# A change to a kernel

A Trainium2 kernel in Tile. Each change is traced through the code before it is run; then its result is given, and at the end why.

## The inputs

From the reference program:

~~~python
D_MODEL = 2048
BATCH = 1
SEQ = 256
DEPTH = 2
CHUNK = 64
PE_DIM = 256
EPS = 1e-6
RNN_WIDTH = 2048
RNN_BLOCKS = 16
RNN_BLOCK = 128
CONV_WIDTH = 4
LRU_C = 8.0
ATT_HEADS = 16
HEAD_DIM = 128
KV_HEADS = 4
ATT_WIDTH = 2048
KV_WIDTH = 512
IDX_HEADS = 16
IDX_DIM = 64
TOPK_MAX = 256
Q_BLOCK = 128
N_BUCKETS = 32
MAX_DISTANCE = 128
SG_CHUNK = 128
SG_GROUPS = 16
SG_GROUP = 128
SG_WIDTH = 2048
EVEN_SPLITS = (RNN_WIDTH, RNN_WIDTH, ATT_WIDTH, KV_WIDTH, KV_WIDTH, ATT_WIDTH, IDX_HEADS * IDX_DIM, IDX_DIM, IDX_HEADS)
EVEN_IN = 2 * RNN_WIDTH + 2 * ATT_WIDTH + 2 * KV_WIDTH + IDX_HEADS * IDX_DIM + IDX_DIM + IDX_HEADS
ODD_IN = 3 * SG_WIDTH
N_EVEN = (DEPTH + 1) // 2
N_ODD = DEPTH // 2
kernel_name = 'hybrid_rglru_dsa_sgu_trunk'
_first_inputs = setup_inputs
~~~

The reference program's inputs, by name, type and shape:

~~~text
x: float32 [1, 256, 2048]
p: float32 [2, 1, 256, 256]
norm_gain: float32 [2, 2048]
rel_bias: float32 [32, 16]
even_w_in: float32 [1, 2048, 10320]
conv_w: float32 [1, 4, 2048]
conv_b: float32 [1, 2048]
lru_w_r: float32 [1, 16, 128, 128]
lru_b_r: float32 [1, 16, 128]
lru_w_i: float32 [1, 16, 128, 128]
lru_b_i: float32 [1, 16, 128]
lru_lambda: float32 [1, 2048]
q_norm: float32 [1, 128]
k_norm: float32 [1, 128]
even_w_out: float32 [1, 4096, 2048]
odd_w_in: float32 [1, 2048, 6144]
sg_ln_g: float32 [1, 2048]
sg_ln_b: float32 [1, 2048]
sg_w_s: float32 [1, 16, 128, 128]
sg_b_s: float32 [1, 16, 128]
odd_w_out: float32 [1, 2048, 2048]
pe_w: float32 [2, 256, 2048]
pe_gate_norm: float32 [2, 2048]
pe_w_gate: float32 [2, 2048, 2048]
~~~

## The kernel

This version passes the check below. Parts that the changes do not touch are left out, as marked.

~~~python
from collections import deque
from contextlib import ExitStack
import concourse.bass as bass
import concourse.tile as tile
from concourse import mybir
from concourse._compat import with_exitstack
import concourse._compat as _compat
def _quiet(msg, *args, **kwargs):
    pass
_compat.warn_once_per_call_stack = _quiet
_compat.log.warn_once_per_call_stack = _quiet
bass.log.warn_once_per_call_stack = _quiet
F32 = mybir.dt.float32
F32R = mybir.dt.float32r
AF = mybir.ActivationFunctionType
OP = mybir.AluOpType
AX = mybir.AxisListType
PSUM = bass.MemoryType.PSUM
DRAM = bass.MemoryType.DRAM
T = 256
D = 2048
KT = 16
PAIRS = 8
H = 16
KV = 4
IH = 16
EPS = 1e-6
IDX_SCALE = (64 ** -0.5) * (16 ** -0.5)
NEG = -1e30
OUT_OF_RANGE = -3.0e38
TAKEN = -3.4e38
TAKEN_ABOVE = -3.39e38
GELU_C = 0.7978845608028654
GELU_A = 0.044715
C_NG = 0
C_PG = 32
C_CW = 64
C_CB = 128
C_BR = 144
C_BI = 160
C_LAM = 176
C_QN = 192
C_KN = 193
C_ALL = 194
N_BUCKET_COLS = 384
PAIRED = ('o',)
HALVES = ('g0', 'y', 'g1')
O_PAIRS = 2
LOADS_AHEAD = 5
AHEAD = 3
class Kept(list):
    pass
class Chunk:
    def __init__(self, ap, cols, mm, half=False):
        self.ap, self.cols, self.mm, self.half = ap, cols, mm, half
        self.prev = self.next = self.raw = self.hl = None
        self.spawn = []
    def follows(self, prev):
        self.prev = prev
        if prev is not None:
            prev.next = self
class Trunk:
    def __init__(self, ctx, tc, a):
        self.tc, self.nc, self.a = tc, tc.nc, a
        pool = lambda name, bufs, **k: ctx.enter_context(tc.tile_pool(name=name, bufs=bufs, **k))
        self.const = pool("const", 1)
        self.small = pool("small", 4)
        self.wraw = pool("wraw", 14)
        self.whl = pool("whl", 5)
        self.buf = pool("buf", 52)
        self.ps = pool("ps", 8, space=PSUM)
        self.dram = pool("dram", 1, space=DRAM)
        self.chunks = []
        self.bg = []
        self.n = 0
        self.done = set()
    def name(self, s):
        self.n += 1
        return f"{s}{self.n}"
    def t(self, shape=(128, 512), dt=F32, name="t"):
        return self.buf.tile(list(shape), dt, tag="b", name=self.name(name))
    def sm(self, shape, name="s"):
        return self.small.tile(shape, F32, tag="s" + "x".join(map(str, shape)), name=self.name(name))
    def kept(self, shape, name="c"):
        return self.const.tile(list(shape), F32, name=self.name(name))
    def pa(self, name="pa"):
        return self.ps.tile([128, 512], F32, tag="a", name=self.name(name))
    def pg(self, name="pg"):
        return self.ps.tile([128, 512], F32, tag="a", name=self.name(name))
    def spawn(self, gen, delay=0):
        self.bg.append([delay, gen])
    def advance(self):
        for e in list(self.bg):
            if e[0] > 0:
                e[0] -= 1
                continue
            try:
                step = next(e[1])
                e[0] = (step or 1) - 1
            except StopIteration:
                self.bg.remove(e)
    def until(self, *keys):
        while not all(k in self.done for k in keys):
            yield
    def wl(self):
        i = self.wnext
        self.wnext += 1
        return [self.a["w"][i, :, o:o + 1024] for o in (0, 1024)]
    def issue_load(self, j):
        c = self.chunks[j]
        if c.prev is None:
            c.raw = self.wraw.tile([128, 1024], F32, tag="raw", name=self.name("raw"))
            self.nc.sync.dma_start(c.raw[:, :c.cols], c.ap)
    def issue_split(self, j):
        nc = self.nc
        c = self.chunks[j]
        raw = c.raw[:, :c.cols]
        hi = self.whl.tile([128, 1024], F32R, tag="hi", name=self.name("hi"))
        lo = self.whl.tile([128, 1024], F32R, tag="lo", name=self.name("lo"))
        nc.scalar.activation(hi[:, :c.cols], raw, AF.Copy)
        self.last_lo = nc.vector.tensor_tensor(lo[:, :c.cols], raw, hi[:, :c.cols].bitcast(F32), op=OP.subtract)
        c.hl = (hi, lo)
        if c.next is not None:
            c.next.raw = c.raw
            nc.gpsimd.dma_start(c.raw, c.next.ap, accum_op=OP.add)
    def feed(self, j, ahead=AHEAD):
        while self.next_split < len(self.chunks) and self.next_split <= j + ahead:
            while self.next_load < len(self.chunks) and self.next_load <= self.next_split + LOADS_AHEAD:
                self.issue_load(self.next_load)
                self.next_load += 1
            self.issue_split(self.next_split)
            self.next_split += 1
    def unit(self, aps, acts, post, n=512, nk=KT, bank=None, order=None):
        st = {}
        bank = bank or self.pg
        order = order or list(range(nk // 2))
        def mm(c):
            def f(hi, lo):
                if c == order[0]:
                    st["ps"] = [bank(), bank()]
                xs = acts()
                for t in range(2):
                    ts = slice(t * 128, (t + 1) * 128)
                    ps = st["ps"][t][:, :n]
                    for k in range(2):
                        kt = c * 2 + k
                        xh, xl = xs[kt // 2]
                        wh, wl = hi[:, k * n:(k + 1) * n], lo[:, k * n:(k + 1) * n]
                        xh, xl = xh[:, kt % 2, ts], xl[:, kt % 2, ts]
                        self.nc.tensor.matmul(ps, xh, wh, start=(c == order[0] and k == 0), stop=False)
                        self.nc.tensor.matmul(ps, xh, wl, start=False, stop=False)
                        self.last_mm = self.nc.tensor.matmul(ps, xl, wh, start=False, stop=(c == order[-1] and k == 1))
                if c == order[-1]:
                    post(st["ps"])
            return f
        return [Chunk(aps[c], 2 * n, mm(c)) for c in order]
    def wunit(self, acts, post, order=None):
        return self.unit(sum((self.wl() for _ in range(4)), []), acts, post, order=order)
    def put(self, *lists):
        for x in lists:
            self.chunks += x
    def spair(self, p, acts, sums, post, order=(0, 1, 2, 3)):
        nc = self.nc
        blk = lambda b, c: self.a["w7"][p, b, c]
        st = {}
        x = lambda par, t: lambda j, i: acts()[j][i][:, par, t * 128:(t + 1) * 128]
        z = lambda n: lambda j, i: sums()[j][i][:, n]
        def first(b):
            if st.get(b) is None:
                st[b] = self.pg(b)
                return True
            return False
        def mm(b, a, c):
            def f(hi, lo):
                new = first(b)
                for k in range(2):
                    j = 2 * c + k
                    wh, wl = hi[:, k * 512:(k + 1) * 512], lo[:, k * 512:(k + 1) * 512]
                    ah, al = a(j, 0), a(j, 1)
                    nc.tensor.matmul(st[b], ah, wh, start=new and k == 0, stop=False, skip_group_check=True)
                    nc.tensor.matmul(st[b], al, wh, start=False, stop=False, skip_group_check=True)
                    self.last_mm = nc.tensor.matmul(st[b], ah, wl, start=False, stop=(c == order[3] and k == 1),
                                                    skip_group_check=True)
                if c == order[3]:
                    after[b].pop(0)()
            return f
        def z_p1():
            st["p1"] = self.t(name="p1")
            nc.scalar.activation(st["p1"], st["Z"], AF.Copy)
        def z_p2():
            st["c11"] = self.t(name="c11")
            nc.scalar.activation(st["c11"], st["Z"], AF.Copy)
        def v_p5():
            st["c22"] = self.t(name="c22")
            nc.vector.tensor_tensor(st["c22"], st["V"], st["p1"], op=OP.add)
        def u_p6():
            st["c12"] = self.t(name="c12")
            nc.vector.tensor_tensor(st["c12"], st["U"], st["p1"], op=OP.add)
        def v_p3():
            nc.vector.scalar_tensor_tensor(st["c12"], st["V"], -1.0, st["c12"], op0=OP.mult, op1=OP.subtract)
        def u_p7():
            nc.vector.scalar_tensor_tensor(st["c22"], st["U"], -1.0, st["c22"], op0=OP.mult, op1=OP.subtract)
            post[1](Kept([st["c12"], st["c22"]]))
        def u_p4():
            nc.vector.tensor_tensor(st["p1"], st["U"], st["p1"], op=OP.add)
            post[0](Kept([st["c11"], st["p1"]]))
        after = {"Z": [z_p1, z_p2], "V": [v_p5, v_p3], "U": [u_p6, u_p7, u_p4]}
        out, chains = [], {}
        for b, w, chain, a in (("Z", 0, 0, x(0, 0)), ("V", 1, 0, z(1)), ("Z", 2, 1, x(1, 0)), ("U", 3, 0, z(2)),
                               ("V", 3, 2, z(3)), ("U", 1, 2, z(0)), ("U", 2, 0, x(1, 1))):
            for i, c in enumerate(order):
                q = Chunk(blk(w, c), 1024, mm(b, a, c), half=i % 2 == 0)
                q.follows(chains.get((chain, c)))
                chains[chain, c] = q
                out.append(q)
        return out
    def half_pair(self, p, acts, sums, st, post):
        nc = self.nc
        x = lambda par, t: lambda j, i: acts()[j][i][:, par, t * 128:(t + 1) * 128]
        z = lambda n: lambda j, i: sums()[j][i][:, n]
        def mm(b, a, c, new, then):
            def f(hi, lo):
                if new and c == 0:
                    st[b] = self.pg(b)
                for k in range(2):
                    wh, wl = hi[:, k * 512:(k + 1) * 512], lo[:, k * 512:(k + 1) * 512]
                    ah, al = a(2 * c + k, 0), a(2 * c + k, 1)
                    nc.tensor.matmul(st[b], ah, wh, start=new and c == 0 and k == 0, stop=False, skip_group_check=True)
                    nc.tensor.matmul(st[b], al, wh, start=False, stop=False, skip_group_check=True)
                    self.last_mm = nc.tensor.matmul(st[b], ah, wl, start=False, stop=(c == 1 and k == 1),
                                                    skip_group_check=True)
                if c == 1:
                    then()
            return f
        def copy(o, b):
            def f():
                st[o] = self.t(name=o)
                nc.scalar.activation(st[o], st[b], AF.Copy)
            return f
        def add(o, b, q):
            def f():
                st[o] = self.t(name=o)
                nc.vector.tensor_tensor(st[o], st[b], st[q], op=OP.add)
            return f
        def neg(o, b):
            nc.vector.scalar_tensor_tensor(st[o], st[b], -1.0, st[o], op0=OP.mult, op1=OP.subtract)
        def p6():
            add("c12", "U", "c22")()
            neg("c12", "p3")
        def done(i, o0, o1):
            hs = st["h%d" % i]
            for h, o in zip(hs, (o0, o1)):
                nc.vector.tensor_tensor(h, h, st[o], op=OP.add)
            post[i](Kept(hs))
        def p7():
            neg("c22", "U")
            done(1, "c12", "c22")
        def p4():
            add("c21", "U", "p1")()
            done(0, "c11", "c21")
        out, chains = [], {}
        for b, w, chain, a, new, then in (
                ("Z", 0, 0, x(0, 0), True, copy("p1", "Z")), ("W", 3, 2, z(3), True, copy("p3", "W")),
                ("V", 1, 0, z(1), True, add("c22", "V", "p1")), ("Z", 2, 1, x(1, 0), False, copy("c11", "Z")),
                ("U", 3, 0, z(2), True, p6), ("U", 1, 2, z(0), False, p7), ("U", 2, 0, x(1, 1), False, p4)):
            for c in range(2):
                q = Chunk(self.a["w7h"][p, w, c], 1024, mm(b, a, c, new, then), half=c == 0)
                q.follows(chains.get((chain, c)))
                chains[chain, c] = q
                out.append(q)
        return out
    def half_stage(self, key, prev, acts, task, *args, before=None, lead=4, tail=3):
        pre = (lambda c: before(c)) if before else (lambda c: [])
        st = {}
        def rest(i):
            def f(ps):
                st["h%d" % i] = []
                for t in range(2):
                    h = self.t(name="h")
                    self.nc.scalar.activation(h, ps[t], AF.Copy)
                    st["h%d" % i].append(h)
            aps = [None] * 4 + self.wl() + self.wl()
            return self.unit(aps, acts, f, order=[4, 5, 6, 7])
        full = lambda c: pre(c) + self.wunit(acts, self.post(task, c, *args))
        cs = full(2) + rest(1) + rest(0) + full(3)
        ss = self.half_pair(HALVES.index(key), acts, lambda: self.ssum[key], st,
                            [self.post(task, c, *args) for c in (0, 1)])
        ss = ss[:10] + pre(1) + [None, None] + ss[10:12] + pre(0) + [None, None] + ss[12:]
        self.put(cs[:lead])
        cs = cs[lead:]
        n = len(ss) - ss.count(None)
        free = len(cs) - tail - ss.count(None)
        due = 0
        for q in ss:
            if q is None:
                self.chunks.append(cs.pop(0))
                continue
            self.chunks.append(q)
            due += free
            while due >= n:
                due -= n
                self.chunks.append(cs.pop(0))
        self.chunks += cs
    def zip(self, cs, pairs, tail=0, extra=((), ())):
        cs, ss = list(cs), []
        for i, p in enumerate(pairs):
            last = i + 1 == len(pairs)
            ss += p[0 if i == 0 else 4:20]
            ss += [None, *extra[0], *p[20:24], *extra[1]] if last and extra[0] else p[20:24]
            ss += ([None] * (2 if extra[1] else 3) if last else pairs[i + 1][:4]) + p[24:]
        n = len(ss) - ss.count(None)
        free = len(cs) - tail - ss.count(None)
        out, due = [], 0
        for q in ss:
            if q is None:
                out.append(cs.pop(0))
                continue
            out.append(q)
            due += free
            if due >= n:
                due -= n
                out.append(cs.pop(0))
        self.chunks += out + cs
    def sums(self, src, g):
        nc = self.nc
        xe = self.t([128, T], name="xe")
        nc.scalar.activation(xe, src[:, 0], AF.Copy, scale=g[0])
        a11, a21 = xe[:, 0:128], xe[:, 128:256]
        a12, a22 = src[:, 1, 0:128], src[:, 1, 128:256]
        s = self.t([128, 4, 128], name="s")
        nc.vector.scalar_tensor_tensor(s[:, 1], a22, g[1], a21, op0=OP.mult, op1=OP.subtract)
        nc.vector.tensor_tensor(s[:, 0], a11, a21, op=OP.subtract)
        nc.vector.scalar_tensor_tensor(s[:, 3], a12, g[1], a11, op0=OP.mult, op1=OP.subtract)
        nc.vector.scalar_tensor_tensor(s[:, 2], s[:, 1], -1.0, a11, op0=OP.mult, op1=OP.subtract)
        nc.vector.tensor_tensor(s[:, 3], s[:, 1], s[:, 3], op=OP.subtract)
        return s
    def split(self, src, gain=None, scale=None):
        nc = self.nc
        hi = self.t(src.shape, F32R, "xh")
        lo = self.t(src.shape, F32R, "xl")
        if gain is not None:
            for s in range(2):
                g = gain[:, s:s + 1]
                nc.scalar.activation(hi[:, s], src[:, s], AF.Copy, scale=g)
                nc.vector.scalar_tensor_tensor(lo[:, s], src[:, s], g, hi[:, s].bitcast(F32),
                                               op0=OP.mult, op1=OP.subtract)
        elif scale is not None:
            nc.scalar.activation(hi, src, AF.Copy, scale=scale)
            nc.vector.scalar_tensor_tensor(lo, src, scale, hi.bitcast(F32), op0=OP.mult, op1=OP.subtract)
        else:
            nc.scalar.activation(hi, src, AF.Copy)
            nc.vector.tensor_tensor(lo, src, hi.bitcast(F32), op=OP.subtract)
        return hi, lo
    def fm(self, a0, a1, name="fm"):
        pt = self.pa(name)
        with self.tc.issue_after(self.last_mm.ins):
            for k in range(2):
                for t, x in ((0, a0), (1, a1)):
                    self.nc.tensor.transpose(pt[:, k * T + t * 128:k * T + (t + 1) * 128],
                                             x[:, k * 128:(k + 1) * 128], self.ident)
        return pt.rearrange("p (a b) -> p a b", a=2)
    def rms(self, ss, key):
        nc = self.nc
        m = self.sm([128, 2])
        nc.vector.tensor_reduce(m, ss, axis=AX.X, op=OP.add)
        nc.vector.tensor_scalar(m, m, 1.0 / D, EPS, op0=OP.mult, op1=OP.add)
        r = self.kept([128, 4], "r" + key)
        nc.gpsimd.tensor_tensor(r[:, 0:2], m, self.mhalf[:, 0:2], op=OP.pow)
        nc.gpsimd.tensor_scalar(r[:, 2:4], r[:, 0:2], 0.5, None, op0=OP.mult)
        self.r[key] = r
        self.done.add("r" + key)
    def rt(self, key, t):
        return self.r[key][:, t:t + 1]
    def rth(self, key, t):
        return self.r[key][:, 2 + t:3 + t]
    def consts(self):
        nc, a = self.nc, self.a
        self.cols = self.kept([128, C_ALL], "cols")
        nc.sync.dma_start(self.cols, a["cols"])
        self.ident = self.kept([128, 128], "ident")
        nc.gpsimd.dma_start(self.ident, a["ident"])
        self.mhalf = self.kept([128, 8], "mhalf")
        nc.gpsimd.memset(self.mhalf, -0.5)
        warm = self.kept([128, 8], "warm")
        nc.scalar.activation(warm, self.mhalf, AF.Tanh)
        self.r = {}
    def bias_table(self):
        nc, a = self.nc, self.a
        rel = self.kept([32, H], "rel")
        nc.gpsimd.dma_start(rel, a["rel_bias"])
        oh = self.kept([32, N_BUCKET_COLS], "oh")
        nc.gpsimd.dma_start(oh, a["onehot"])
        yield 4
        ps = self.pa("bt")
        with self.tc.issue_after(self.last_mm.ins):
            nc.tensor.matmul(ps[:H, :N_BUCKET_COLS], rel, oh, start=True, stop=True)
        sb = self.kept([H, N_BUCKET_COLS], "bt")
        nc.scalar.activation(sb, ps[:H, :N_BUCKET_COLS], AF.Copy)
        bd = self.bias_d = self.dram.tile([H, 128, 512], F32, name="bias_d")
        yield
        nc.scalar.dma_start(bass.AP(tensor=bd.tensor, offset=bd.offset, ap=[[128 * 512, H], [513, 128], [1, 383]]),
                            sb[:, None, :383].to_broadcast([H, 128, 383]))
        self.done.add("bias")
    def lru_params(self):
        nc = self.nc
        lam = self.cols[:, C_LAM:C_LAM + 16]
        sm = lambda: self.kept([128, 16], "lp")
        ab, e, w, w2, acc, den = sm(), sm(), sm(), sm(), sm(), sm()
        self.sp2, self.spm4 = sm(), sm()
        self.hbr, self.hbi = sm(), sm()
        nc.vector.scalar_tensor_tensor(ab, lam, -1.0, lam, op0=OP.mult, op1=OP.max)
        nc.vector.tensor_scalar(self.hbr, self.cols[:, C_BR:C_BR + 16], 0.5, None, op0=OP.mult)
        nc.vector.tensor_scalar(self.hbi, self.cols[:, C_BI:C_BI + 16], 0.5, None, op0=OP.mult)
        nc.scalar.activation(e, ab, AF.Exp, scale=-1.0)
        nc.vector.tensor_scalar(den, e, 2.0, None, op0=OP.add)
# ... lines 416 to 515 left out
    def evac(self, ps, key, name):
        out = []
        for t in range(2):
            x = ps[t] if isinstance(ps, Kept) else self.t(name=name)
            self.nc.scalar.activation(x, ps[t], AF.Copy, scale=self.rt(key, t))
            out.append(x)
        return out
    def head_sums(self, xs, ss):
        sq = self.t([128, 128], name="sq")
        for t in range(2):
            for h in range(4):
                x = xs[t][:, h * 128:(h + 1) * 128]
                self.nc.vector.scalar_tensor_tensor(sq, x, 1.0, x, op0=OP.mult, op1=OP.mult, accum_out=ss[:, t, h:h + 1])
    def flat(self, x):
        return x.rearrange("p a b -> p (a b)")
# ... lines 531 to 556 left out
    def v_task(self, ps):
        self.v = self.evac(ps, "x", "v")
        self.done.add("v")
        yield
    def q_task(self, g, ps):
        nc = self.nc
        qs = self.evac(ps, "x", "q")
# ... lines 564 to 578 left out
        for p in range(2):
            self.spawn(self.head_pair(g, p, qT[p]), 0)
            yield 5
    def head_pair(self, g, p, qT):
# ... lines 583 to 600 left out
        yield
        parts = ((0, 256, 1), (256, 384, 0))
        mx = self.sm([128, 4])
        sm = self.sm([128, 4])
        for h in range(2):
            l = self.t([128, 384], name="L")
            for i, (c0, c1, t) in enumerate(parts):
                x = 2 * i + h
                nc.vector.scalar_tensor_tensor(l[:, c0:c1], lg[h][:, c0:c1], self.rq[g][:, t, 2 * p + h:2 * p + h + 1],
                                               bm[h][:, c0:c1], op0=OP.mult, op1=OP.add)
                nc.vector.tensor_reduce(mx[:, x:x + 1], l[:, c0:c1], axis=AX.X, op=OP.max, negate=True)
            L.append(l)
            yield
        for h in range(2):
            for i, (c0, c1, t) in enumerate(parts):
                x = 2 * i + h
                nc.scalar.activation(L[h][:, c0:c1], L[h][:, c0:c1], AF.Exp, bias=mx[:, x:x + 1],
# ... lines 618 to 633 left out
        for h in range(2):
# ... lines 635 to 637 left out
            nc.tensor.matmul(po[:, o1:o1 + 128], PT[h][:, 256:384], self.v[1][:, kv], start=False, stop=True)
        yield from self.until(f"gb{g}")
        y = self.t(name="yb")
        for h in range(2):
# ... lines 642 to 647 left out
        yield
        self.yb[2 * g + p] = self.split(self.fm(y[:, 0:T], y[:, T:2 * T], "ybt"))
        yield
    def gb_task(self, g, ps):
        nc = self.nc
        out = []
        for t in range(2):
            th = self.t(name="gb")
            nc.scalar.activation(th, ps[t], AF.Tanh, scale=self.rth("x", t))
            nc.vector.scalar_tensor_tensor(th, th, 1.0, ps[t], op0=OP.add, op1=OP.mult)
            out.append(th)
        self.sgb[g] = out
        self.done.add(f"gb{g}")
        yield
    def ga_task(self, c, ps):
        nc = self.nc
        xs = self.evac(ps, "x", "ga")
        out = []
        for t in range(2):
            th = self.t(name="th")
            nc.scalar.activation(th, ps[t], AF.Tanh, scale=self.rth("x", t))
            nc.vector.scalar_tensor_tensor(th, th, 1.0, xs[t], op0=OP.add, op1=OP.mult)
            out.append(th)
        yield
# ... lines 672 to 676 left out
    def xa_task(self, c, ps):
        nc = self.nc
        xs = self.evac(ps, "x", "xa")
        yield 2
        st = [None, None]
        for p in range(2):
            o = p * T
            xa = self.fm(xs[0][:, o:o + T], xs[1][:, o:o + T], "xat")
            yield from self.lru_gates(2 * c + p, xa, st, p)
        yield
        for a0, d, ti in st:
            nc.scalar.activation(d, d, AF.Sqrt)
        for a0, d, ti in st:
            nc.gpsimd.tensor_tensor(d, d, ti, op=OP.mult)
        yield 2
        for p, (a0, d, ti) in enumerate(st):
            j = 2 * c + p
            h = self.t([128, 2, T], name="hs")
            for s in range(2):
                nc.vector.tensor_tensor_scan(h[:, s], a0[:, s], d[:, s], 0.0, op0=OP.mult, op1=OP.add)
            yield from self.until(f"ga{j}")
            nc.vector.scalar_tensor_tensor(h, h, 0.5, self.sga.pop(j), op0=OP.mult, op1=OP.mult)
            yield
            self.ya[j] = self.split(h)
    def lru_gates(self, j, xa, st, p):
        nc = self.nc
        col = lambda c: self.cols[:, c:c + 1]
        w = self.t([128, 4, 128], name="lw")
        nc.gpsimd.dma_start(w, self.a["lru_w"][j])
        xc = self.t([128, 2, T], name="xc")
        for s in range(2):
            f = 2 * j + s
            nc.scalar.activation(xc[:, s], xa[:, s], AF.Identity, bias=col(C_CB + f), scale=col(C_CW + 48 + f))
        for s in range(2):
            f = 2 * j + s
            for k in (1, 2, 3):
                nc.vector.scalar_tensor_tensor(xc[:, s, k:], xa[:, s, :T - k], col(C_CW + (3 - k) * 16 + f),
                                               xc[:, s, k:], op0=OP.mult, op1=OP.add)
        wh, wl = self.split(w)
        yield
        xh, xl = self.split(xc)
        yield 2
        th = []
        for gate, b in ((0, self.hbr), (1, self.hbi)):
            pg = self.pa("gate")
            x = self.t([128, 2, T], name="tg")
            for s in range(2):
                g, o = gate * 2 + s, pg[:, s * T:(s + 1) * T]
                nc.tensor.matmul(o, wh[:, g], xh[:, s], start=True, stop=False)
                nc.tensor.matmul(o, wh[:, g], xl[:, s], start=False, stop=False)
                nc.tensor.matmul(o, wl[:, g], xh[:, s], start=False, stop=True)
            for s in range(2):
                f = 2 * j + s
                nc.scalar.activation(x[:, s], pg[:, s * T:(s + 1) * T], AF.Tanh, bias=b[:, f:f + 1], scale=0.5)
            th.append(x)
        yield
        tr, ti = th
        d = self.t([128, 2, T], name="tt")
        a0 = self.t([128, 2, T], name="a0")
        for s in range(2):
            f = 2 * j + s
            nc.scalar.activation(d[:, s], tr[:, s], AF.Tanh, bias=self.sp2[:, f:f + 1], scale=self.sp2[:, f:f + 1])
            nc.scalar.activation(a0[:, s], tr[:, s], AF.Exp, bias=self.spm4[:, f:f + 1], scale=self.spm4[:, f:f + 1])
        nc.vector.scalar_tensor_tensor(ti, ti, 1.0, xc, op0=OP.add, op1=OP.mult)
        yield
        nc.vector.scalar_tensor_tensor(d, a0, 1.0, d, op0=OP.add, op1=OP.mult)
        nc.vector.tensor_scalar(a0, d, -1.0, 1.0, op0=OP.mult, op1=OP.add)
        nc.vector.scalar_tensor_tensor(d, d, 2.0, d, op0=OP.subtract, op1=OP.mult)
        nc.vector.tensor_scalar(d, d, 0.0, -0.25, op0=OP.min, op1=OP.mult)
        st[p] = (a0, d, ti)
    def squares(self, h, key, c, t):
        if key not in self.ss:
            self.ss[key] = self.kept([128, 2, 4], "ss")
            self.nss[key] = 0
        j = self.t(name="junk")
        self.nc.scalar.activation(j, h, AF.Square, accum_out=self.ss[key][:, t, c:c + 1])
    def to_acts(self, hs, c, key, gain_col):
        for p in range(2):
            j = 2 * c + p
            o = p * T
            g = self.cols[:, gain_col + 2 * j:gain_col + 2 * j + 2]
            pt = self.fm(hs[0][:, o:o + T], hs[1][:, o:o + T], "ht")
            self.hs.setdefault(key, {})[j] = self.split(pt, g)
            if key in PAIRED or key in HALVES and j < 4:
                self.spawn(self.sums_task(key, j, self.sums(pt, (g[:, 0:1], g[:, 1:2]))))
        for t in range(2):
            self.squares(hs[t], key, c, t)
        self.nss[key] += 1
        if self.nss[key] == 4:
            self.rms(self.ss[key], key)
    def sums_task(self, key, j, s):
        self.ssum.setdefault(key, {})[j] = self.split(s)
        yield
    def load_x(self, c, name="xr"):
        xs = []
        for t in range(2):
            x = self.t(name=name)
            self.nc.sync.dma_start(x, self.a["x"][t * 128:(t + 1) * 128, c * 512:(c + 1) * 512])
            xs.append(x)
        return xs
    def add_x_task(self, c, ps):
        xs = self.load_x(c)
        yield
        for t in range(2):
            self.nc.vector.tensor_tensor(xs[t], ps[t], xs[t], op=OP.add)
        self.h[c] = xs
    def park(self, c):
        hs = self.h.pop(c)
        for t in range(2):
            self.hd[c, t] = self.dram.tile([128, 512], F32, name=self.name("hd"))
            self.nc.sync.dma_start(self.hd[c, t], hs[t])
    def fetch(self, c):
        self.h[c] = []
        for t in range(2):
            h = self.t(name="hr")
            self.nc.sync.dma_start(h, self.hd[c, t])
            self.h[c].append(h)
    def add_h_task(self, c, layer, ps):
        if layer == 1:
            self.fetch(c)
            yield
        hs = self.h[c]
        for t in range(2):
            self.nc.vector.tensor_tensor(hs[t], ps[t], hs[t], op=OP.add)
        yield
        if layer == 1 and "g1" in PAIRED:
            self.park(c)
        self.to_acts(hs, c, f"g{layer}", C_PG + 16 * layer)
        yield
    def gate_task(self, c, layer, ps):
        nc = self.nc
        yield from self.until(f"rg{layer}")
        key = f"g{layer}"
        e = self.e.pop((layer, c))
        if layer == 1 and "g1" in PAIRED:
            self.fetch(c)
            yield
        hs = self.h[c]
        last = layer == 1 and c == 3
        step = 256 if last else 512
        for t in range(2):
            z = self.t(name="z")
# ... lines 819 to 825 left out
        if layer == 0:
            self.park(c)
            yield 2
            self.to_acts(hs, c, "o", C_NG + 16)
        yield
    def load_p(self, layer):
        p = self.t([128, 2, T], name="p")
        self.nc.gpsimd.dma_start(p, self.a["pT"][layer])
        yield 2
        self.pT[layer] = {0: self.split(p)}
    def gelu2(self, xs):
        nc = self.nc
        ys = []
# ... lines 839 to 848 left out
    def ov_task(self, c, ps):
# ... lines 850 to 855 left out
        for t in range(2):
            nc.vector.bn_stats(self.st[t][:, c], vs[t])
            self.ov[c, t] = vs[t]
        yield
        if len(self.ov) == 8:
            yield from self.ln()
    def load_ln(self, c):
        self.lnp[c] = []
        for src in ("ln_g", "ln_b"):
            x = self.t(name=src)
            ap = self.a[src]
            self.nc.gpsimd.dma_start(x, bass.AP(tensor=ap.tensor, offset=ap.offset + c * 512, ap=[[0, 128], [1, 512]]))
            self.lnp[c].append(x)
    def ln(self):
# ... lines 870 to 881 left out
        for i, c in enumerate((2, 3, 0, 1)):
# ... lines 883 to 886 left out
            for t in range(2):
                v = self.ov[c, t]
                nc.vector.scalar_tensor_tensor(v, v, mv[t][:, 0:1], g, op0=OP.subtract, op1=OP.mult)
                nc.vector.scalar_tensor_tensor(v, v, sc[t][:, 1:2], b, op0=OP.mult, op1=OP.add)
# ... lines 891 to 906 left out
    def ou_task(self, c, ps):
        us = self.evac(ps, "o", "u")
        yield from self.gelu2(us)
        self.u[c] = us
        self.done.add(f"u{c}")
    def mix_task(self, c):
# ... lines 913 to 915 left out
        for t in range(2):
            pm = self.pa("mix")
            for i in range(4):
                s = slice(i * 128, (i + 1) * 128)
                nc.tensor.matmul(pm[:, s], self.ws[c][:, i], self.ov[c, t][:, s], start=True, stop=True)
            u = self.u[c][t]
            for i in range(4):
# ... lines 923 to 927 left out
    def og_task(self, c, ps):
# ... lines 929 to 931 left out
        for t in range(2):
            y = self.t(name="og")
            nc.scalar.activation(y, ps[t], AF.Tanh, scale=self.rth("o", t))
            nc.vector.scalar_tensor_tensor(y, y, 1.0, ps[t], op0=OP.add, op1=OP.mult)
# ... lines 936 to 938 left out
        for p in range(2):
            o = p * T
            yt = self.fm(ys[0][:, o:o + T], ys[1][:, o:o + T], "yt")
            self.y[2 * c + p] = self.split(yt, scale=0.25)
            if "y" in PAIRED or "y" in HALVES and 2 * c + p < 4:
                self.spawn(self.sums_task("y", 2 * c + p, self.sums(yt, (0.25, 0.25))))
        yield
    def post(self, task, *args, delay=0):
        return lambda ps: self.spawn(task(*args, ps), delay)
    def come(self, key):
        return ([4, 5, 6, 7, 2, 3, 0, 1], (2, 3, 1, 0)) if key in PAIRED else (list(range(8)), (0, 1, 2, 3))
    def stage(self, key, prev, p, acts, task, *args, before=None, lead=5, tail=0):
        if key in HALVES:
            return self.half_stage(key, prev, acts, task, *args, before=before)
        pre = (lambda c: before(c)) if before else (lambda c: [])
        order, by4 = self.come(prev)
        if key not in PAIRED:
            for c in range(4):
                self.put(pre(c), self.wunit(acts, self.post(task, c, *args), order=order))
            return
        plain = sum((pre(c) + self.wunit(acts, self.post(task, c, *args), order=order) for c in (2, 3)), [])
        pair = self.spair(p, acts, lambda: self.ssum[key], [self.post(task, c, *args) for c in (0, 1)], order=by4)
        self.put(plain[:lead])
        self.zip(plain[lead:], [pair], tail, (pre(1), pre(0)))
    def gate_layer(self, layer, p, **kw):
        e = lambda c: self.unit([self.a["pe_w"][layer, c]], lambda: self.pT[layer],
                                lambda ps: self.e.__setitem__((layer, c), ps), nk=2, bank=self.pa)
        self.stage(f"g{layer}", "y" if layer else "", p, lambda: self.hs[f"g{layer}"], self.gate_task, layer, before=e, **kw)
    def program(self):
        nc, a = self.nc, self.a
        self.wnext = 0
        self.next_load = self.next_split = 0
        self.rq, self.sgb, self.yb, self.sga, self.ya, self.ss = {}, {}, {}, {}, {}, {}
        self.h, self.hs, self.pT, self.e, self.ov, self.u, self.y = {}, {}, {}, {}, {}, {}, {}
        self.nss = {}
        self.st, self.lnp = None, {}
        self.xs, self.ssum, self.hd = {}, {}, {}
        xs = lambda: self.xs
        for i in range(3):
            self.put(self.unit([a["idx_w"][i, :, o * 736:(o + 1) * 736] for o in range(8)], xs,
                               self.post(self.idx_task, i), n=368))
        wu = lambda acts, task, *args, **kw: self.put(self.wunit(acts, self.post(task, *args), **kw))
        wu(xs, self.k_task)
        wu(xs, self.v_task)
        for g in range(4):
            wu(xs, self.q_task, g)
            wu(xs, self.gb_task, g)
        for c in range(4):
            wu(xs, self.xa_task, c)
            wu(xs, self.ga_task, c)
        for c in range(4):
            wu(lambda: self.yb, self.add_x_task, c)
        for c in range(4):
            wu(lambda: self.ya, self.add_h_task, c, 0)
        self.chunks[-8].spawn.append(lambda: self.load_p(0))
        index = {k: i for i, k in enumerate(PAIRED)}
        mark = len(self.chunks)
        self.gate_layer(0, index.get("g0"))
        by2, by4 = self.come("g0")
        self.chunks[mark + 18].spawn.append(self.odd_params)
        hs, so = lambda: self.hs["o"], lambda: self.ssum["o"]
        tasks = (self.ov_task, self.ou_task, self.og_task)
        plain = [self.wunit(hs, self.post(task, c), order=by2)
                 for i, task in enumerate(tasks) for c in range(2 if i < O_PAIRS else 0, 4)]
        pairs = [self.spair(len(PAIRED) + i - 1 if i else index["o"], hs, so, [self.post(task, 0), self.post(task, 1)],
                            order=by4) for i, task in enumerate(tasks[:O_PAIRS])]
        for c in range(4):
            plain[2][0].spawn.append(lambda c=c: self.mix_task(c))
        plain = sum(plain, [])
        self.put(plain[:4])
        self.zip(plain[4:], pairs, tail=3 if O_PAIRS == 3 else 10)
        n = len(self.chunks)
        self.stage("y", "o" if O_PAIRS == 3 else "", index.get("y"), lambda: self.y, self.add_h_task, 1)
        self.chunks[n + 8].spawn.append(lambda: self.load_p(1))
        self.gate_layer(1, index.get("g1"), tail=3)
        x = []
        def load_xt(j):
            t = self.t([128, 2, T], name="x")
            nc.sync.dma_start(t, a["xT"][:, 2 * j:2 * j + 2])
            x.append(t)
        with self.tc.manual_schedule():
# ... lines 1020 to 1022 left out
            self.issue_load(1)
            load_xt(1)
            self.issue_load(2)
            for j in range(2, PAIRS):
                load_xt(j)
            self.next_load = 3
            for j in range(PAIRS):
                g = self.cols[:, C_NG + 2 * j:C_NG + 2 * j + 2]
                if j in (0, 1, 3):
                    self.feed(-1, {0: 1, 1: 2, 3: 3}[j])
                self.xs[j] = self.split(x[j], g)
        def x_norm():
            for c in range(4):
                for t, v in enumerate(self.load_x(c, "xn")):
                    if t == 0:
                        self.squares(v, "x", c, t)
                    else:
                        nc.vector.scalar_tensor_tensor(v, v, 1.0, v, op0=OP.mult, op1=OP.mult,
                                                       accum_out=self.ss["x"][:, t, c:c + 1])
                yield
            self.rms(self.ss["x"], "x")
        self.spawn(x_norm(), 8)
        self.spawn(self.bias_table(), 8)
        for j in range(len(self.chunks)):
            if j == 96:
                with self.tc.issue_after(self.last_lo.ins):
                    self.lru_params()
            c = self.chunks[j]
            for mk in c.spawn:
                self.spawn(mk())
            self.feed(j)
            c.mm(*c.hl)
            if not c.half:
                self.advance()
        while self.bg:
            self.advance()
@with_exitstack
def trunk(ctx, tc, a):
    Trunk(ctx, tc, a).program()
def _buckets():
    import numpy as np
    large = ((8, 8), (12, 9), (16, 10), (23, 11), (32, 12), (46, 13), (64, 14), (91, 15))
    oh = np.zeros((32, N_BUCKET_COLS), np.float32)
    for m in range(N_BUCKET_COLS):
        rel = m - 255
        n = abs(rel)
        b = n if n < 8 else [v for lo, v in large if n >= lo][-1]
        oh[b + (16 if rel > 0 else 0), m] = 1.0
    return oh
def _layout(i):
    import numpy as np
    c = lambda v: np.ascontiguousarray(np.asarray(v))
    def tm(w):
        n = w.shape[1] // 512
        return w.reshape(4, 4, 128, n, 512).transpose(3, 0, 2, 1, 4).reshape(n * 4, 128, 2048)
    colsf = lambda v: np.asarray(v).reshape(-1, 128).T
    we = np.asarray(i["even_w_in"])[0]
    wo = np.asarray(i["even_w_out"])[0]
    od = np.asarray(i["odd_w_in"])[0]
    oo = np.asarray(i["odd_w_out"])[0]
    wg = np.asarray(i["pe_w_gate"])
    o = np.cumsum([0, 2048, 2048, 2048, 512, 512, 2048, 1024, 64, 16])
    xa, ga, q, k, v, gb, iq, ik, iw = (we[:, o[n]:o[n + 1]] for n in range(9))
    parts = [tm(k), tm(v)]
    for b in range(4):
        s = slice(512 * b, 512 * (b + 1))
        parts += [tm(q[:, s]), tm(gb[:, s])]
    for b in range(4):
        s = slice(512 * b, 512 * (b + 1))
        parts += [tm(xa[:, s]), tm(ga[:, s])]
    ov, ou, og = od[:, 2048:4096], od[:, :2048], od[:, 4096:]
    seven = lambda w: w[:, :1024].reshape(4, 2, 2, 128, 2, 512).transpose(2, 4, 0, 3, 1, 5).reshape(4, 4, 128, 1024)
    tm2 = lambda w: w.reshape(2, 4, 128, 512).transpose(0, 2, 1, 3).reshape(2, 128, 2048)
    def plain(key, w):
        if key in HALVES:
            return np.concatenate([tm(w[:, 1024:1536]), tm2(w[1024:, 512:1024]), tm2(w[1024:, :512]), tm(w[:, 1536:])])
        return tm(w[:, 1024:] if key in PAIRED else w)
    parts += [tm(wo[2048:]), tm(wo[:2048]), plain("g0", wg[0]), plain("o", ov), plain("o", ou), tm(og[:, 1024:] if O_PAIRS == 3 else og),
              plain("y", oo), plain("g1", wg[1])]
    whole = {"g0": wg[0], "o": ov, "y": oo, "g1": wg[1]}
    half = lambda w: w[:1024, :1024].reshape(2, 2, 2, 128, 2, 512).transpose(2, 4, 0, 3, 1, 5).reshape(4, 2, 128, 1024)
    w7h = np.stack([half(whole[k]) for k in HALVES])
    w7 = np.stack([seven(whole[k]) for k in PAIRED] + [seven(w) for w in (ou, og)[:O_PAIRS - 1]])
    idx = np.concatenate([ik, iw, iq], axis=1).reshape(KT, 128, 3, 368).transpose(2, 1, 0, 3).reshape(3, 128, KT * 368)
    pe = np.asarray(i["pe_w"]).reshape(2, 2, 128, 4, 512).transpose(0, 3, 2, 1, 4).reshape(2, 4, 128, 1024)
    cols = np.concatenate([colsf(i["norm_gain"]), colsf(i["pe_gate_norm"]), colsf(np.asarray(i["conv_w"])[0]),
                           colsf(i["conv_b"]), colsf(i["lru_b_r"]), colsf(i["lru_b_i"]), colsf(i["lru_lambda"]),
                           colsf(i["q_norm"]), colsf(i["k_norm"])], axis=1)
    lw = np.stack([np.asarray(i["lru_w_r"])[0], np.asarray(i["lru_w_i"])[0]]).reshape(2, PAIRS, 2, 128, 128)
    lw = lw.transpose(1, 3, 0, 2, 4).reshape(PAIRS, 128, 4, 128)
    wsT = np.asarray(i["sg_w_s"])[0].reshape(4, 4, 128, 128).transpose(0, 3, 1, 2)
    return {
        "w": np.concatenate(parts, axis=0),
        "w7": c(w7),
        "w7h": c(w7h),
        "idx_w": c(idx),
        "pe_w": c(pe),
        "cols": c(cols),
        "lru_w": c(lw),
        "wsT": c(wsT),
        "b_s": c(np.asarray(i["sg_b_s"])[0].T),
        "ln_g": c(np.asarray(i["sg_ln_g"])[0]),
        "ln_b": c(np.asarray(i["sg_ln_b"])[0]),
        "rel_bias": c(i["rel_bias"]),
        "x": c(np.asarray(i["x"])[0]),
        "xT": c(np.asarray(i["x"])[0].reshape(T, KT, 128).transpose(2, 1, 0)),
        "pT": c(np.asarray(i["p"])[:, 0].reshape(2, T, 2, 128).transpose(0, 3, 2, 1)),
        "ident": np.eye(128, dtype=np.float32),
        "onehot": _buckets(),
    }
def kernel(**inputs):
    import numpy as np
    import concourse.bacc as bacc
    from concourse.bass_utils import run_bass_kernel_spmd
    nc = bacc.Bacc("TRN2", target_bir_lowering=False, num_devices=1)
    arrays = _layout(inputs)
    a = {k: nc.dram_tensor("in_" + k, list(v.shape), F32, kind="ExternalInput").ap() for k, v in arrays.items()}
    a["out"] = nc.dram_tensor("out", [T, D], F32, kind="ExternalOutput").ap()
    with tile.TileContext(nc) as tc:
        trunk(tc, a)
    r = run_bass_kernel_spmd(nc, [{"in_" + k: v for k, v in arrays.items()}], core_ids=[0])
    return np.asarray(r.results[0]["out"]).reshape(1, T, D)
~~~

## The check

Each version is built for the chip and then run in the instruction-level simulator with its race detector on. The run must end, and the outputs must be finite and agree with the reference within bounds. A version can fail by a data race, a semaphore race, a deadlock, NaN or inf, wrong values, a read of memory that it has not written, or a refusal by the build. The simulator fills memory that was never written with NaN and refuses most reads of bytes that still belong to an earlier tile. Tile gives a tile its slot at its first write; tiles of one tag take their slots in the order in which the code first writes them, while other ready work may be reordered; a deadlock over slots is found when the kernel is built.

## Change 1, to the kernel above

~~~diff
--- before.py
+++ after.py
@@ -44,7 +44,7 @@
 C_ALL = 194
 N_BUCKET_COLS = 384
 PAIRED = ('o',)
-HALVES = ('g0', 'y', 'g1')
+HALVES = ('ya',)
 O_PAIRS = 2
 LOADS_AHEAD = 5
 AHEAD = 3
@@ -698,6 +698,8 @@
             nc.vector.scalar_tensor_tensor(h, h, 0.5, self.sga.pop(j), op0=OP.mult, op1=OP.mult)
             yield
             self.ya[j] = self.split(h)
+            if j < 4:
+                self.spawn(self.sums_task("ya", j, self.sums(h, (1.0, 1.0))))
     def lru_gates(self, j, xa, st, p):
         nc = self.nc
         col = lambda c: self.cols[:, c:c + 1]
@@ -988,8 +990,7 @@
             wu(xs, self.ga_task, c)
         for c in range(4):
             wu(lambda: self.yb, self.add_x_task, c)
-        for c in range(4):
-            wu(lambda: self.ya, self.add_h_task, c, 0)
+        self.stage("ya", "", None, lambda: self.ya, self.add_h_task, 0)
         self.chunks[-8].spawn.append(lambda: self.load_p(0))
         index = {k: i for i, k in enumerate(PAIRED)}
         mark = len(self.chunks)
@@ -1097,9 +1098,9 @@
         if key in HALVES:
             return np.concatenate([tm(w[:, 1024:1536]), tm2(w[1024:, 512:1024]), tm2(w[1024:, :512]), tm(w[:, 1536:])])
         return tm(w[:, 1024:] if key in PAIRED else w)
-    parts += [tm(wo[2048:]), tm(wo[:2048]), plain("g0", wg[0]), plain("o", ov), plain("o", ou), tm(og[:, 1024:] if O_PAIRS == 3 else og),
+    parts += [tm(wo[2048:]), plain("ya", wo[:2048]), plain("g0", wg[0]), plain("o", ov), plain("o", ou), tm(og[:, 1024:] if O_PAIRS == 3 else og),
               plain("y", oo), plain("g1", wg[1])]
-    whole = {"g0": wg[0], "o": ov, "y": oo, "g1": wg[1]}
+    whole = {"ya": wo[:2048], "g0": wg[0], "o": ov, "y": oo, "g1": wg[1]}
     half = lambda w: w[:1024, :1024].reshape(2, 2, 2, 128, 2, 512).transpose(2, 4, 0, 3, 1, 5).reshape(4, 2, 128, 1024)
     w7h = np.stack([half(whole[k]) for k in HALVES])
     w7 = np.stack([seven(whole[k]) for k in PAIRED] + [seven(w) for w in (ou, og)[:O_PAIRS - 1]])
~~~

### Trace

1. The diff, in order.
- `HALVES` becomes `('ya',)`, so g0, y and g1 run plain and ya takes `half_stage`.
- `xa_task` gains, for j < 4, `self.sums(h, (1.0, 1.0))` and a spawned `sums_task`. These are tiles of tag "b".
- `program` replaces four plain units over `self.ya` by `self.stage("ya", ...)`.
- `_layout` packs `wo[:2048]` through `plain` and adds "ya" to `whole`.

2. Do the weights line up? `half_stage` draws full(2), then rest(1), rest(0), full(3), consuming 4+2+2+4 rows of `w`. `plain("ya")` packs columns 1024:1536 (4 rows), the lower half of 512:1024 (2), the lower half of :512 (2), then 1536: (4). `w7h` has one entry and `HALVES.index("ya")` is 0. g0, y and g1 each consume and pack 16 rows. These agree.

3. Are the operands of `sums(h, ...)` legal? `h` is SBUF [128,2,256]. `scale=g[0]` is the immediate 1.0, and 1.0 is also an immediate in `scalar_tensor_tensor`. `src[:,1,128:256]` lies inside `h`. `self.split(h)` only reads `h`, so the sums see the final values. This closes.

4. Is `hs["g0"][0]` present when g0 starts? `p4` posts `add_h_task(0)` on a chunk with `half=False`. Its advance runs the add and the next runs `to_acts`. Three tail chunks and a pe chunk precede the first g0 read. For c=3 the pe chunk's advance calls `to_acts`, while j=6 is read seven chunks later. `self.h[0..3]` come from add_x tasks. `chunks[-8]` exists. Each closes.

5. PSUM in the ya stage: Z, W, V and U hold at most four banks, and a plain unit adds two. With 8 banks, at least two remain for `fm`. This is the same mix that `half_stage` made for the old keys, and the c=0/1 results land in SBUF, so the count closes.

6. Slots of tag "b", `pool("buf", 52)`. Each `split` makes two tiles, hi and lo.
- `self.xs`: 8 pairs, 16 slots, read up to the last chunk of ga(3).
- `self.yb`: 8 pairs, 16 slots, read up to add_x(3), which is after all xa and ga units.
- `self.ya`: 2 per j, held until the ya stage.
- New `ssum["ya"]`: 2 per j for j=0..3, read first by `half_pair` in the ya stage. That is 8 slots held across xa(2), ga(2), xa(3), ga(3) and add_x.

7. First trip, c=0: 16+16 is 32, leaving 20 for transients. Ample. After c=1, before the change: 32+8=40, leaving 12. After the change: 32+8+8=48, leaving 4.

8. Middle trip, `xa_task(2)`: `evac` takes 2. `lru_gates` p=0 then takes `w`, `xc`, `wh`, `wl`, with `xs[0]`, `xs[1]` still alive for the p=1 transpose: 6 tiles against 4. At p=1, `a0`, `d`, `ti` of p=0 plus `xc`, `wh`, `wl`, `xh`, `xl` make 8. The old budget of 12 covers this; 4 does not.

9. Could later releases rescue it? The `xs` pairs are freed only after ga(3)'s matmuls, and those need the units xa(3) and ga(3) to obtain banks. Tiles of tag "a" are first written in code order. `pa("gate")` of `xa_task(2)` comes a few advances into ga(2), before xa(3)'s banks. The gate matmul reads `xh`, a "b" tile that cannot get a slot. So xa(3)'s banks stay behind it, and ga(3) never finishes. The `yb` pairs are freed later still, and `ya` and `ssum` later again. The wait closes on itself.

10. Does the timing of `sums_task` spare c=2? `xa_task(1)` makes about fifteen advances, across ga(1) and xa(2), so its sums come near the start of `xa_task(2)`. If part slips, c=3 meets 16+16+12+8=52, with nothing free for `evac`. That alone could be relieved by ga(3) releasing `xs`, so c=2 is the stronger case. The `evac` and `th` tiles of `ga_task`, partly left out, add only demand.

11. Weighing: layout, operands and key order hold. The eight long-lived sums tiles exceed the 52 slots while `xs` and `yb` are both live, on every schedule that keeps the first-write order. The forecast is a slot deadlock, found at build.

Verdict before the run: it deadlocks (chance of passing: 12 in 100).

### Result

The version deadlocked.

~~~text
DeadlockException: Deadlock detected!
Tile xl923_4252 (needed by I-4254, InstTensorTensor from kernel.py::352) is waiting for a slot of tag 'b' of pool 'buf' (bufs=52); all of that tag's slots are held by lw920_4240, s913_4207, xa903_4177, xa904_4179, xc921_4242, xh21_117, xh26_129, xh28_135, xh33_147, xh35_153, xh364_1665, xh37_159, xh393_1808, xh39_165, xh41_171, xh465_2128, xh494_2271, xh566_2591, xh595_2734, xh677_3092, xh706_3235, xh798_3691, xh810_3731, xh814_3743, xh824_3785, xh898_4161, xh910_4201, xh914_4213, xh922_4251, xl22_118, xl27_130, xl29_136, xl34_148, xl365_1666, xl36_154, xl38_160, xl394_1809, xl40_166, xl42_172 [cut]
Tile hi977_4501 (needed by I-4503, InstActivation from kernel.py::120) is waiting for a slot of tag 'hi' of pool 'whl' (bufs=5); all of that tag's slots are held by hi942_4339, hi947_4364, hi955_4406, hi964_4438, hi970_4463.
Tile raw1023_4727 (needed by I-4728, InstDMACopy from kernel.py::113) is waiting for a slot of tag 'raw' of pool 'wraw' (bufs=14); all of that tag's slots are held by raw1003_4643, raw1010_4667, raw1018_4705, raw941_4337, raw946_4362, raw954_4404, raw963_4436, raw969_4461, raw976_4499, raw982_4529, raw985_4551, raw988_4573, raw991_4591, raw995_4613.
If the tiles on a line above must be live at the same time, raise bufs= for their tag or give some of them another tag.
  line 1142, in kernel: with tile.TileContext(nc) as tc:
~~~

## Trying a fix

Step 8 found it. `xl923_4252` is the lo tile beside the held `xh922_4251`: `split(w)` in `lru_gates`, waiting with `lw920`, `xc921`, `xa903` and `xa904` held. `s913_4207` is a sums tile, taken while xs and yb still fill tag 'b'; the holder list is cut.

~~~diff
--- before.py
+++ after.py
@@ -699,6 +699,11 @@
             yield
             self.ya[j] = self.split(h)
-            if j < 4:
-                self.spawn(self.sums_task("ya", j, self.sums(h, (1.0, 1.0))))
+    def ya_sums(self):
+        for j in range(4):
+            hi, lo = self.ya[j]
+            h = self.t([128, 2, T], name="ys")
+            self.nc.vector.tensor_tensor(h, hi.bitcast(F32), lo.bitcast(F32), op=OP.add)
+            self.ssum.setdefault("ya", {})[j] = self.split(self.sums(h, (1.0, 1.0)))
+            yield
     def lru_gates(self, j, xa, st, p):
         nc = self.nc
@@ -991,5 +996,7 @@
         for c in range(4):
             wu(lambda: self.yb, self.add_x_task, c)
+        mark = len(self.chunks)
         self.stage("ya", "", None, lambda: self.ya, self.add_h_task, 0)
+        self.chunks[mark].spawn.append(self.ya_sums)
         self.chunks[-8].spawn.append(lambda: self.load_p(0))
         index = {k: i for i, k in enumerate(PAIRED)}
~~~

The xa stage regains its old demand. The sums are rebuilt from hi plus lo over the first four ya chunks, after the last reads of xs and yb and before W reads them. The later peak is near 48 of 52: ya 16, h 8, sums 8, pair tiles 10, g0 activations 4, junk 2. Risks are rounding in hi plus lo, and a slot or bank wait in the ya or plain g0 stage that the first deadlock hid; both look small. Chance of passing: 82 in 100.

The patched version passed the check.

The run confirms that moving the sums clears the slot deadlock with `buf` still at 52 and that values made from hi plus lo stay within bounds; it was not run on a chip. The patch cures the fault for the check. It gives up making the sums during the xa stage and adds four rebuilding adds. The forecast's "pair tiles 10" should be at most 9, so its sum is 47: `c21` is first written after `p3`, `c12` and `c22` are done.

## Why change 1 failed

The deciding rule, first writes of one tag in code order from a fixed slot count, comes from the check's text and the message. Before the change, the xa stage kept only xs, yb and ya pairs for long, 32+8=40 slots when c=2's gates run. The `ssum` pairs of the old keys were made only after the xs reads had ended. The patched version returns the gates to that margin.

On a chip. The build stops while the instructions are being ordered, so no program exists and nothing reaches a chip.

The trace in hindsight. Steps 6 to 9 decided it, and the cause is the real one.

Step 10's doubt is settled: seven of the eight ya/ssum pairs were already held at c=2, and `s913` still stood as a source tile. Its c=3 sum, 16+16+12+8=52, recounts correctly. The patched version has 16+16+12=44 of 52 there.

Step 8's claim that "The old budget of 12 covers this" and step 10's remark on `ga_task` rest partly on left-out lines of that task.

To carry over. When a change makes derived tiles ahead of their reader, add their slots to every long-lived tile of the same tag at the busiest intervening task. Then check whether what would free a slot lies behind the blocked first write.
